# A change to a kernel

A Trainium2 kernel in Tile for eight cores. Each change is traced through the code before it is run; then its result is given, and at the end why.

## The inputs

From the reference program:

~~~python
D_MODEL = 2048
BATCH = 1
SEQ = 512
DEPTH = 1
HEAD_DIM = 128
D_MIX = D_MODEL
D_CONV = D_MIX // 4
D_FOX = (3 * D_MIX) // 8
D_NSA = D_MIX - D_CONV - D_FOX
H_FOX = D_FOX // HEAD_DIM
H_NSA = D_NSA // HEAD_DIM
NSA_KV_HEADS = 2
NSA_GROUP = H_NSA // NSA_KV_HEADS
NSA_KV_DIM = NSA_KV_HEADS * HEAD_DIM
CONV_WIDTH = 3
Q_BLOCK = 128
CMP_LEN = 32
CMP_STRIDE = 16
CMP_HIDDEN = 256
SEL_LEN = 64
SEL_TOPK = 16
WINDOW = 512
REL_BUCKETS = 32
REL_MAX_DIST = 128
NORM_EPS = 1e-6
NEG_BIG = -1e30
FORCED_SCORE = 1e4
N_IN = 4 * D_CONV + 4 * D_FOX + H_FOX + 2 * D_NSA + 6 * NSA_KV_DIM + 3 * H_NSA
kernel_name = "hybrid_conv_fox_nsa_trunk"
_drawn_inputs = setup_float32
def setup_float32(seed: int = 0) -> dict:
    key = jax.random.key(0)
    ks = jax.random.split(key, 18)
    f32 = jnp.float32
    def nrm(k, shape, sc):
        return jax.random.normal(k, shape, f32) * sc
    flat_cmp = CMP_LEN * HEAD_DIM
    return {
        'x': nrm(ks[0], (BATCH, SEQ, D_MODEL), 1.0),
        'c': nrm(ks[1], (BATCH, D_MODEL), 1.0),
        'w_ada': nrm(ks[2], (DEPTH, D_MODEL, 3 * D_MODEL), 0.5 * D_MODEL ** -0.5),
        'b_ada': nrm(ks[3], (DEPTH, 3 * D_MODEL), 0.02),
        'pre_norm': 1.0 + nrm(ks[4], (DEPTH, D_MODEL), 0.05),
        'post_norm': 1.0 + nrm(ks[5], (DEPTH, D_MODEL), 0.05),
        'w_in': nrm(ks[6], (DEPTH, D_MODEL, N_IN), D_MODEL ** -0.5),
        'b_forget': jax.random.uniform(ks[7], (DEPTH, H_FOX), f32, 1.0, 4.0),
        'conv_w': nrm(ks[8], (DEPTH, CONV_WIDTH, D_CONV), CONV_WIDTH ** -0.5),
        'cmp_pe_k': nrm(ks[9], (DEPTH, CMP_LEN, HEAD_DIM), 0.5),
        'cmp_w1_k': nrm(ks[10], (DEPTH, flat_cmp, CMP_HIDDEN), flat_cmp ** -0.5),
        'cmp_w2_k': nrm(ks[11], (DEPTH, CMP_HIDDEN, HEAD_DIM), 2.0 * CMP_HIDDEN ** -0.5),
        'cmp_pe_v': nrm(ks[12], (DEPTH, CMP_LEN, HEAD_DIM), 0.5),
        'cmp_w1_v': nrm(ks[13], (DEPTH, flat_cmp, CMP_HIDDEN), flat_cmp ** -0.5),
        'cmp_w2_v': nrm(ks[14], (DEPTH, CMP_HIDDEN, HEAD_DIM), 2.0 * CMP_HIDDEN ** -0.5),
        'w_out': nrm(ks[15], (DEPTH, D_MIX, D_MODEL), D_MIX ** -0.5),
        'rel_bias': nrm(ks[16], (REL_BUCKETS, H_NSA), 0.5),
    }
def setup_float32(seed=0):
    import zlib
    import numpy as np
    out = dict(_drawn_inputs(seed))
    spreads = {}
    factors = {'post_norm': 3.658, 'cmp_pe_k': 3.112}
    for name, (base, spread) in spreads.items():
        noise = np.random.default_rng([zlib.crc32(name.encode()), seed]).standard_normal(out[name].shape)
        drawn = base * np.exp(spread * noise) if base else spread * noise
        out[name] = __import__('jax').numpy.asarray(drawn.astype(out[name].dtype))
    for name, factor in factors.items():
        out[name] = (out[name] * factor).astype(out[name].dtype)
    return out
def setup_inputs():
    return {k: jnp.asarray(v).astype(jnp.bfloat16) for k, v in setup_float32(0).items()}
~~~

## The kernel

This version passes the check below. Parts that the changes do not touch are left out, as marked.

~~~python
import math
import numpy as np
import concourse.bass as bass
from concourse import mybir
from concourse.kernels.custom_comms.operand import DstId, remote_transfer
from concourse.libnrt import PhysicalAddress, get_dma_mask_from_physical, logical_to_physical_core_id
F32 = mybir.dt.float32
BF = mybir.dt.bfloat16
AF = mybir.ActivationFunctionType
OP = mybir.AluOpType
AX = mybir.AxisListType
GROUP = [list(range(8))]
NEG = -1.0e30
SCALE = 128 ** -0.5
def input_shard_spec():
    c8 = ("core_a", "core_b", "hbm")
    return {
        "x": (None, c8, None),
        "c": (None, c8),
        "w_ada": (None, c8, None),
        "w_out": (None, None, c8),
        "cmp_w1_k": (None, None, ("core_b", "hbm")),
        "cmp_w1_v": (None, None, ("core_b", "hbm")),
    }
ORDER = """
    fc0-11 zt0 fc12-12 zt1 S0 zm0 S1 max0 S2 exp0 max1 fc13-13 zm1 max2 fc14-14 exp1 fc15-15 norm0
    exp2 S3 norm1 cva0 flip0 S4 cvd0 pt0 fc16-16 norm2 fc17-18 max3 fc19-19 max4 mlp exp3 norm3
    fc20-20 pb fc21-22 hth fc23-23 hid flip1 fc24-24 snd_hid pt1 pv0 flip2 exp4 fc25-25 flip3 pt2
    pv1 norm4 fc26-26 pt3 pv2 pv3 flip4 fc27-27 pt4 ckv pv4 fc28-28 kcvc fc29-29 ymF0 fc30-31
    snd_yF0 Sc cva1 cvd1 S5 snd_cv nmc gpart Pdx max5 Pc S6 exp5 czt gp norm5 S7 snd_gp czv pTc
    flip5 PTc S8 max6 cg0 pt5 max7 pvc0 exp6 pv5 ymN0 max8 exp7 oA0-2 S9 gcol norm6 exp8 oA3-3 norm7
    oA4-5 snd_yN0 flip6 snd_yC0 max9 cg1 flip7 pt6 norm8 exp9 pv6 flip8 ymF1 pt7 oA6-7 norm9 oA8-8
    pt8 oA9-9 pv7 flip9 oA10-10 pvc1 pt9 snd_yF1 oA11-11 snd_yC1 pv8 oA12-12 rtab pv9 oA13-14 ymN1
    oA15-17 snd_yN1 oA18-21 sqA0 oA22-25 snd_ssA0 oA26-29 ggm oA30-31 oB0-1 sqA1 oB2-2 ygA0 oB3-5
    snd_ssA1 ygA1 oB6-9 sstA0 oB10-10 powA0 oB11-13 foA0 oB14-17 sqB0 ygB0 oB18-18 p2pA0 oB19-20
    sstA1 oB21-22 powA1 oB23-23 snd_ssB0 oB24-24 foA1 oB25-30 p2pA1 oB31-31 sqB1 ygB1 sstB0 snd_ssB1
    powB0 foB0 p2pB0 sstB1 powB1 foB1 p2pB1
"""
def _bucket(n):
    n = np.maximum(n, 0)
    nf = np.maximum(n, 16).astype(np.float32)
    large = 16 + (np.log(nf / np.float32(16)).astype(np.float32) / np.float32(math.log(8.0))
                  * np.float32(16)).astype(np.int32)
    return np.where(n < 16, n, np.minimum(large, 31))
def _tables():
    import ml_dtypes
# ... lines 47 to 52 left out
    rev = np.eye(32)[::-1]
    def put(blocks):
        t = np.zeros((128, 128))
        for src, dst in blocks:
            t[32 * src:32 * src + 32, 32 * dst:32 * dst + 32] = rev
        return t
    t0 = put([(3, j) for j in range(4)])
# ... lines 60 to 83 left out
def kernel(tc, ins, outs):
# ... lines 85 to 88 left out
    w_ada = ins["w_ada"][0]
    onehot_d, ident_d, tabs_d, percore_d = [nc.inline_tensor(t, name=f"tab{i}") for i, t in enumerate(_tables())]
    def after(inst, other):
        tc.add_manual_dep(inst.ins, other.ins.name,
                          mybir.DependencyInfo(mybir.DependencyClass.Sync, mybir.DependencyReason.DATA),
                          reason="dma order")
        return inst
# ... lines 96 to 100 left out
    ):
        def ct(shape, dt, name, tag=None):
            return cp.tile(shape, dt, name=name, tag=tag or name)
        def mm(shape, dt, name):
            return pp.tile(shape, dt, name=name, tag="mm", bufs=3)
        def ps(shape, dt, name):
            return pp.tile(shape, dt, name=name, tag="s", bufs=3)
        def pt(shape, dt, name):
            return pp.tile(shape, dt, name=name, tag="pt", bufs=2)
        modall = ct([128, 8, 32], F32, "modall")
        gateall = ct([128, 8, 16], F32, "gateall")
        xr = ct([64, 8, 256], BF, "xr")
        xnT = ct([128, 16, 8, 64], BF, "xnT")
        wfg = ct([128, 8, 48], BF, "wfg")
        kvall = ct([128, 8, 3, 512], BF, "kvall")
        fall = ct([6, 2, 8, 32], F32, "fall")
        hidall = ct([64, 8, 62], BF, "hidall")
        qz = ct([128, 8, 192], BF, "qz")
        cv = ct([128, 8, 136], BF, "cv")
        yall = [ct([128, 16, 8, 32], BF, f"yall{i}") for i in range(2)]
        ssall = [ct([128, 9], F32, f"ssall{i}") for i in range(4)]
        fin = [ct([128, 2, 8, 256], BF, f"fin{i}") for i in range(2)]
        dests = [modall, gateall, xr, xnT, wfg, kvall, fall, hidall, qz, cv, *yall, *ssall, *fin]
        w_v = w_in.rearrange("(k p) c -> p k c", p=128)
        wada_v = w_ada.rearrange("(k p) c -> p k c", p=128)
        with tc.collective(replica_groups=GROUP, shared_outs=[d[:] for d in dests], sems=30) as cc:
            sems = iter(cc.sems)
            def send(dst, src, pat, rearr=False):
                s = next(sems)
                kw = {"rearrange": pat} if rearr else {"repeat": pat}
                inc = cc.remote_dma_broadcast_einops(dst, src, remote_sem=s, **kw)
                cc.wait_inc(s, inc, acquire=[dst])
            xo = ct([64, 2048], BF, "xo")
            nc.sync.dma_start(out=xo[:], in_=x[:, :])
            warm = ct([1, 8], F32, "warm")
            nc.vector.memset(warm[:], 0.0)
            ident = ct([128, 128], BF, "ident")
            c2 = ct([2, 128], BF, "c2")
            nc.scalar.dma_start(out=c2[:], in_=ins["c"][0].rearrange("(k p) -> k p", p=128))
            nc.scalar.activation(warm[:], warm[:], AF.Tanh)
            nc.scalar.dma_start(out=ident[:], in_=ident_d[:, :])
            wada = ct([128, 2, 4096], BF, "wada", "big")
            for q in range(4):
                nc.sync.dma_start(out=wada[:, :, 1024 * q:1024 * q + 1024], in_=wada_v[:, :, 1024 * q:1024 * q + 1024])
            rel = ct([33, 7], BF, "rel")
            nc.vector.memset(rel[:], 0.0)
            nc.vector.memset(rel[32:33, :], NEG)
            small = ct([76, 128], BF, "small")
            pid = nc.sync.partition_id()
            pid_v = nc.vector.partition_id()
            pid_g = nc.gpsimd.partition_id()
            wkv = ct([128, 16, 384], BF, "wkv", "t5")
            off_kv = pid * 384 + 2816 + (pid // 4) * 1542
            cuts = [0, 2, 6, 11, 16]
            def load_kv(q):
                k0, k1 = cuts[q], cuts[q + 1]
                return nc.sync.dma_start(out=wkv[:, k0:k1, :], in_=w_v[:, k0:k1, bass.ds(off_kv, 384)])
            onehot = ct([33, 800], BF, "onehot")
            load_kv(0)
            load_kv(1)
            nc.sync.dma_start(out=onehot[:], in_=onehot_d[:, bass.ds(224 - pid * 32, 800)])
            th = ct([2, 128], F32, "th")
            nc.scalar.activation(th[:], c2[:], AF.Tanh, scale=0.5)
            cs = ct([2, 128], BF, "cs")
            nc.vector.scalar_tensor_tensor(cs[:], th[:], 1.0, c2[:], OP.add, OP.mult)
            bf6 = ct([6, 1], BF, "bf6")
            def small_loads():
                nc.scalar.dma_start(out=small[0:48, :], in_=ins["b_ada"][0].rearrange("(r p) -> r p", p=128))
                nc.scalar.dma_start(out=small[48:64, :], in_=ins["pre_norm"][0].rearrange("(r p) -> r p", p=128))
                nc.scalar.dma_start(out=small[64:76, :], in_=ins["conv_w"][0].rearrange("j (k p) -> (j k) p", p=128))
                nc.scalar.dma_start(out=rel[0:32, 0:6], in_=ins["rel_bias"][:, :])
                nc.scalar.dma_start(out=bf6[:], in_=ins["b_forget"].rearrange("o h -> h o"))
            neghalf = ct([128, 4], F32, "neghalf")
            nc.gpsimd.memset(neghalf[:], -0.5)
            sq = ct([64, 2048], BF, "sq", "t2")
            ss = ct([64, 2], F32, "ss")
            nc.scalar.activation(sq[:, 0:1024], xo[:, 0:1024], AF.Square, accum_out=ss[:, 0:1])
            small_loads()
            nc.vector.scalar_tensor_tensor(sq[:, 1024:2048], xo[:, 1024:2048], 1.0, xo[:, 1024:2048], OP.mult, OP.mult, accum_out=ss[:, 1:2])
            ms = ct([64, 1], F32, "ms")
            nc.vector.tensor_tensor(ms[:], ss[:, 0:1], ss[:, 1:2], OP.add)
            nc.vector.tensor_scalar(ms[:], ms[:], 1.0 / 2048, 1e-6, OP.mult, OP.add)
            rs = ct([64, 1], F32, "rs")
            nc.gpsimd.tensor_tensor(rs[:], ms[:], neghalf[0:64, 0:1], OP.pow)
            pct = pt([128, 2], BF, "pct")
            nc.tensor.transpose(pct[:], cs[:], ident[0:2, 0:2])
# ... lines 187 to 189 left out
            def ada_mm(t0, t1):
                for t in range(t0, t1):
                    for k in range(2):
                        nc.tensor.matmul(pmod[:, t:t + 1], wada[:, k, t * 128:(t + 1) * 128], cT[:, k:k + 1],
                                         start=t == 0 and k == 0, stop=k == 1, skip_group_check=True)
            pwarm = mm([128, 512], F32, "pwarm")
            def spin(n):
                for _ in range(n):
                    nc.tensor.matmul(pwarm[:], ident[:], wada[:, 0, 0:512], start=True, stop=True)
            ada_mm(0, 16)
            xn = ct([64, 2048], BF, "xn", "t4")
# ... lines 201 to 208 left out
            def send_x(q):
                k0, k1 = cuts[q], cuts[q + 1]
                send(xnT[:, k0:k1], xoT[:, k0:k1], "R p t f -> S p t R f")
# ... lines 212 to 235 left out
            vd = nc.dram_tensor("vd", [7, 800], BF)
# ... lines 237 to 249 left out
            FX = ct([128, 768], BF, "FX")
            bx = ct([128, 2, 512], BF, "bx")
            by = ct([64, 2, 512], BF, "by")
            for a in range(2):
                o = 256 * (1 - a)
                nc.sync.dma_start(out=bx[:, a], in_=bass.AP(vd, 800 + o, [[800, 4], [1, 32], [1, 512]]))
                nc.sync.dma_start(out=by[:, a], in_=bass.AP(vd, o, [[4000, 2], [1, 32], [1, 512]]))
            nc.sync.dma_start(out=FX[96:128, 0:512], in_=bass.AP(vd, 800 * 6, [[1, 32], [1, 512]]))
            nc.sync.dma_start(out=FX[96:128, 512:768], in_=bass.AP(vd, 800 * 6 + 256, [[1, 32], [1, 256]]))
            tabs = ct([128, 8, 128], BF, "tabs")
            nc.sync.dma_start(out=tabs[:].rearrange("p a f -> p (a f)"), in_=tabs_d[:, :])
            wco = ct([128, 2, 16, 256], BF, "wco", "big")
            wcv = wco[:, 0]
            wo = wco[:, 1]
            pe = ct([64, 128], BF, "pe")
            nc.sync.dma_start(out=pe[0:32, :], in_=ins["cmp_pe_k"][0])
            nc.sync.dma_start(out=pe[32:64, :], in_=ins["cmp_pe_v"][0])
            def load_cv(q):
                return nc.sync.dma_start(out=wcv[:, 8 * q:8 * q + 8], in_=w_v[:, 8 * q:8 * q + 8, bass.ds(pid * 256, 256)])
            load_cv(0)
            w1 = ct([128, 32, 64], BF, "w1", "t1")
            w2 = ct([64, 2, 4, 128], BF, "w2")
            nc.sync.dma_start(out=w2[:, 0], in_=ins["cmp_w2_k"][0].rearrange("(r h) d -> h r d", h=64))
            nc.sync.dma_start(out=w2[:, 1], in_=ins["cmp_w2_v"][0].rearrange("(r h) d -> h r d", h=64))
            cvs = ct([128, 8, 2, 2, 34], BF, "cvs")
            nc.gpsimd.memset(cvs[:, 0, :, 0, 0:2], 0.0)
            nc.gpsimd.memset(FX[0:96, :], 0.0)
            zero6 = ct([6, 512], F32, "zero6")
            nc.gpsimd.memset(zero6[:], 0.0)
            G = ct([128, 2, 5], F32, "G")
            nc.gpsimd.memset(G[:], 1.0)
            for i in range(4):
                nc.gpsimd.memset(ssall[i][:, 8:9], 1e-6)
            Gc = ct([128, 2, 2], F32, "Gc")
            nc.gpsimd.memset(Gc[:], 0.0)
            kcv = ct([128, 2, 544], BF, "kcv")
            hT = xnT[:].rearrange("p k r f -> p k (r f)")
            kvs = ct([128, 3, 512], BF, "kvs", "t4")
            pk = [mm([128, 512], F32, f"pk{t}") for t in range(3)]
            def kv_mm(k, t):
                nc.tensor.matmul(pk[t][:], wkv[:, k, t * 128:(t + 1) * 128], hT[:, k], start=k == 0, stop=k == 15)
            for k in range(16):
                shift, scale = ash[:, k:k + 1], ash[:, 16 + k:17 + k]
                if k % 4 == 3:
                    nc.scalar.activation(hT[:, k], hT[:, k], AF.Identity, bias=shift, scale=scale)
                else:
                    nc.vector.tensor_scalar(hT[:, k], hT[:, k], scale, shift, OP.mult, OP.add)
                if k == 2:
                    pace = ct([128, 1], BF, "pace")
                    nc.gpsimd.tensor_copy(pace[:], hT[:, 2, 0:1])
                    send_x(3)
                    send(wfg[:], wfgo[:].rearrange("p j c -> p (j c)"), "R p f -> S p R f")
                if k < 12:
                    for t in range(3):
# ... lines 304 to 308 left out
            for a in range(2):
                nc.gpsimd.tensor_copy(how[:, :, a], hT[:, :, bass.ds(256 * a + pid_g * 32, 32)])
            kts = [wp.tile([128, 512], BF, name="kt", tag="kt", bufs=3) for _ in range(3)]
            nc.scalar.copy(kts[0][:], pk[0][:])
# ... lines 313 to 320 left out
            fa = ct([6, 64], F32, "fa")
            nc.scalar.activation(fa[:], fz[:], AF.Abs)
            fe = ct([6, 64], F32, "fe")
            nc.scalar.activation(fe[:], fa[:], AF.Exp, scale=-1.0)
            pg = pt([64, 18], F32, "pg")
            for k in range(16):
                nc.tensor.matmul(pg[:], how[:, k].rearrange("p a f -> p (a f)"), wfgk[:, k, 6:24], start=k == 0, stop=k == 15)
            gt = ct([64, 18], F32, "gt")
            nc.scalar.activation(gt[:], pg[:], AF.Tanh, scale=0.5)
            fl = ct([6, 64], F32, "fl")
            nc.scalar.activation(fl[:], fe[:], AF.Ln, bias=1.0)
            nc.scalar.activation(warm[:], warm[:], AF.Tanh)
            qzs = ct([128, 8, 3, 2, 32], BF, "qzs", "t3")
            def kv_form(t):
                pn_ = pt([128, 512], BF, "pnat")
                for b in range(4):
                    nc.tensor.transpose(pn_[:, b * 128:(b + 1) * 128], kts[t][:, b * 128:(b + 1) * 128], ident[:])
                nc.vector.tensor_scalar(kts[t][:], kts[t][:], percore[:, 4 + t:5 + t], None, OP.mult)
                return nc.vector.scalar_tensor_tensor(kvs[:, t], pn_[:], percore[:, t:t + 1], kts[t][:], OP.mult, OP.add)
            def kv_send(t):
                send(kvall[:, :, t], kvs[:, t], "R p f -> S p R f")
            def qz_mm(pq, t, ks):
                for k in ks:
                    nc.tensor.matmul(pq[:], wqz[:, k, t * 128:(t + 1) * 128], hT[:, k], start=k == 0, stop=k == 15)
            def qz_evac(pq, t):
                v = pq[:].rearrange("p (a s f) -> p s a f", a=2, s=8)
                nc.scalar.activation(qzs[:, 0:4, t], v[:, 0:4], AF.Copy, scale=percore[:, 7:8])
                return nc.vector.tensor_scalar(qzs[:, 4:8, t], v[:, 4:8], percore[:, 7:8], None, OP.mult)
            xc = ct([128, 4, 256], BF, "xc")
            pn = ct([128, 256], BF, "pn")
            wadag = ct([128, 2, 2048], BF, "wadag", "t5")
            pq = ps([128, 512], F32, "pq")
            qz_mm(pq, 0, range(0, 2))
            kv_form(0)
            kv_send(0)
            gs = ct([64, 18], F32, "gs")
            nc.vector.tensor_scalar(gs[:], gt[:], 0.5, 0.5, OP.mult, OP.add)
            gso = ct([64, 18], F32, "gso")
            nc.vector.tensor_scalar(gso[:], gs[:], percore[0:64, 3:4], None, OP.mult)
# ... lines 360 to 362 left out
            nc.vector.tensor_tensor(fs[:].rearrange("p a f -> p (a f)"), fl[:], fm[:], OP.subtract)
            send(fall[:], fs[:], "R p t f -> S p t R f")
            qz_mm(pq, 0, range(2, 8))
            kv_form(1)
            kv_send(1)
            qz_mm(pq, 0, range(8, 12))
            kv2_i = kv_form(2)
            kv_send(2)
            after(load_cv(1), kv2_i)
            send(xr[:], xo[:].rearrange("p (s f) -> p s f", s=8), "R p S f -> S p R f", rearr=True)
            qz_mm(pq, 0, range(12, 16))
            qz_evac(pq, 0)
            ppe = pt([128, 64], BF, "ppe")
            nc.tensor.transpose(ppe[:], pe[:], ident[0:64, 0:64])
            for g in range(2):
                nc.vector.tensor_copy(kcv[:, g, 512:544], ppe[:, bass.ds((pid_v // 4) * 32, 32)])
            kv = kvall[:].rearrange("p r t f -> p (r t) f")
            for a in range(2):
                rows = slice(32 * a, 32 * a + 32)
                for j, (m0, c0) in enumerate([(2, 4), (2, 5), (1, 1), (1, 2)]):
                    nc.gpsimd.tensor_copy(G[32 * j:32 * j + 32, a, m0:m0 + 3], gs[rows, c0:c0 + 13:6])
                    nc.gpsimd.tensor_copy(Gc[32 * j:32 * j + 32, a, 0:1], gso[rows, 3 + 3 * j:4 + 3 * j])
                for j in range(2):
                    nc.gpsimd.tensor_copy(Gc[32 * j:32 * j + 32, a, 1:2], gso[rows, 15 * j:15 * j + 1])
            pq = ps([128, 512], F32, "pq")
            qz_mm(pq, 1, range(16))
            cum = ct([6, 512], F32, "cum")
            nc.vector.tensor_tensor_scan(cum[:], fall[:].rearrange("p a r f -> p (a r f)"), zero6[:], 0.0, OP.add, OP.add)
            r1 = ct([6, 512], F32, "r1")
            nc.vector.tensor_copy(FX[0:6, 0:512], cum[:])
            nc.vector.tensor_tensor(r1[:], cum[:], FX[0:6, 0:512], OP.subtract)
            nc.vector.tensor_copy(FX[32:38, 0:512], r1[:])
            nc.vector.tensor_tensor(r1[:], r1[:], FX[32:38, 0:512], OP.subtract)
            nc.vector.tensor_copy(FX[64:70, 0:512], r1[:])
            nc.vector.tensor_copy(FX[0:96, 512:768], FX[0:96, 0:256])
            qz_evac(pq, 1)
            pq = ps([128, 512], F32, "pq")
            qz_mm(pq, 2, range(16))
            nc.vector.tensor_copy(kcv[:, :, 0:512], kv[:, bass.ds(12 + (pid_v // 4) * 2, 2), :])
            qz_i = qz_evac(pq, 2)
            for i in range(2):
                nc.scalar.copy(xc[64 * i:64 * i + 64], xr[:].rearrange("p (b i) f -> p i b f", i=2)[:, i])
            send(qz[:], qzs[:].rearrange("p s t a f -> p s (t a f)"), "R p S f -> S p R f", rearr=True)
            qzv = qz[:].rearrange("p r (t f) -> p (r t) f", t=3)
            after(nc.sync.dma_start(out=w1[:], in_=ins["cmp_w1_k"][0].rearrange("(l d) h -> d l h", d=128), cond=pid < 4), qz_i)
            nc.sync.dma_start(out=w1[:], in_=ins["cmp_w1_v"][0].rearrange("(l d) h -> d l h", d=128), cond=pid >= 4)
            nc.sync.dma_start(out=wadag[:], in_=wada_v[:, :, 4096:6144])
            nc.sync.dma_start(out=pn[:], in_=ins["post_norm"][:, bass.ds(pid * 256, 256)].to_broadcast([128, 256]))
            pcs = [None, None]
            def conv_mm(n):
                t, k = divmod(n, 16)
                if k == 0:
                    pcs[t] = mm([128, 512], F32, "pc")
                nc.tensor.matmul(pcs[t][:], wcv[:, k, t * 128:(t + 1) * 128], hT[:, k], start=k == 0, stop=k == 15)
            def conv_evac_a(t):
                nc.scalar.copy(cvs[:, 0:4, t, :, 2:34], pcs[t][:].rearrange("p (a s f) -> p s a f", a=2, s=8)[:, 0:4])
            def conv_evac_v(t):
                pcv = pcs[t][:].rearrange("p (a s f) -> p a s f", a=2, s=8)
                nc.vector.tensor_copy(cvs[:, 4:8, t, :, 2:34], pcv.rearrange("p a s f -> p s a f")[:, 4:8])
                nc.vector.tensor_copy(cvs[:, 1:8, t, 0, 0:2], pcv[:, 0, 0:7, 30:32])
                nc.vector.tensor_copy(cvs[:, 1:8, t, 1, 0:2], pcv[:, 1, 0:7, 30:32])
                nc.vector.tensor_copy(cvs[:, 0, t, 1, 0:2], pcv[:, 0, 7, 30:32])
            def conv_send():
                send(cv[:], cvs[:].rearrange("p s t a f -> p s (t a f)"), "R p S f -> S p R f", rearr=True)
            cvv = cv[:].rearrange("p r (t a f) -> p (r t) a f", t=2, a=2)
            zt = ct([128, 12, 64], BF, "zt")
            sz = ct([128, 12, 64], BF, "sz")
            zin = [qzv[:, 6:12], qzv[:, 18:24]]
            def z_tanh(i):
                nc.scalar.activation(zt[:, 6 * i:6 * i + 6], zin[i], AF.Tanh, scale=0.5)
            def z_silu(i):
                nc.gpsimd.tensor_scalar(zt[:, 6 * i:6 * i + 6], zt[:, 6 * i:6 * i + 6], 0.5, 0.5, OP.mult, OP.add)
                nc.gpsimd.tensor_tensor(sz[:, 6 * i:6 * i + 6], zt[:, 6 * i:6 * i + 6], zin[i], OP.mult)
# ... lines 436 to 441 left out
            def fx(a, w):
                return FX[:, 512:512 + w] if a == 0 else FX[:, 0:w]
            def stage_scores(n):
# ... lines 445 to 447 left out
                R = 32 * len(us)
                S = st[n]["S"] = ps([128, w], F32, "S")
# ... lines 450 to 457 left out
            def rows_of(n):
                return 64 if seq[n][1] == 4 else 128
            def stage_max(n):
                R = rows_of(n)
                nm = st[n]["nm"] = wp.tile([128, 1], F32, name="nm", tag="nm", bufs=4)
                nc.vector.tensor_reduce(nm[0:R], st[n]["S"][0:R], AX.X, OP.max, negate=True)
            def stage_exp(n):
                a, i = seq[n]
                R = rows_of(n)
                w = 256 if a == 0 else 512
                P = st[n]["P"] = wp.tile([128, 512], BF, name="P", tag="P", bufs=3)
                sm = st[n]["sm"] = wp.tile([128, 1], F32, name="sm", tag="sm", bufs=4)
                nc.scalar.activation(P[0:R, 0:w], st[n]["S"][0:R], AF.Exp, bias=st[n]["nm"][0:R], accum_out=sm[0:R])
            def stage_norm(n):
                a, i = seq[n]
                R = rows_of(n)
                w = 256 if a == 0 else 512
                rc = wp.tile([128, 1], F32, name="rc", tag="rc", bufs=4)
                nc.vector.reciprocal(rc[0:R], st[n]["sm"][0:R])
                P = st[n]["P"]
                nc.vector.tensor_scalar(P[0:R, 0:w], P[0:R, 0:w], rc[0:R], G[0:R, a, i:i + 1], OP.mult, OP.mult)
            def stage_flip(n):
                a, i = seq[n]
                R = rows_of(n)
                nb = 2 if a == 0 else 4
                pT = st[n]["pT"] = pt([128, 4, 128], BF, "pT")
                P = st[n]["P"]
                for b in range(nb):
                    nc.tensor.transpose(pT[:, b, 0:R], P[0:R, b * 128:(b + 1) * 128], ident[0:R, 0:R])
            def stage_pt(n):
                R = rows_of(n)
                nb = 2 if seq[n][0] == 0 else 4
                PT = st[n]["PT"] = wp.tile([128, 4, 128], BF, name="PT", tag="PT", bufs=3)
                nc.scalar.copy(PT[:, 0:nb, 0:R], st[n]["pT"][:, 0:nb, 0:R])
            def pv_mm(a, dst, lhsT, rhs):
                nc.tensor.matmul(dst, lhsT, rhs, start=not po_open[a], stop=True, skip_group_check=True)
                po_open[a] = True
            def stage_pv(n):
                a, i = seq[n]
                nb = 2 if a == 0 else 4
                PT = st[n]["PT"]
# ... lines 499 to 501 left out
                for b in range(nb):
                    if i in (2, 3):
                        h = us[0][1]
                        for br in range(2):
                            pv_mm(a, po[a][:, 6 + h:8 + h], kv[:, 18 + 4 * br + h // 3, b * 128:(b + 1) * 128],
                                  PT[:, b].rearrange("p (x y f) -> p y x f", x=2, y=2)[:, br])
                    else:
                        for j, (kind, h, br) in enumerate(us):
                            vt = 6 + h if kind == "f" else 18 + 4 * br + h // 3
                            pv_mm(a, po[a][:, h if kind == "f" else 6 + h], kv[:, vt, b * 128:(b + 1) * 128], PT[:, b, 32 * j:32 * j + 32])
            def pv_cmp(a):
                for (xx, j0, h, nh) in [(0, 0, 1, 2), (0, 2, 3, 2), (1, 0, 0, 1), (1, 1, 5, 1)]:
                    pv_mm(a, po[a][:, 6 + h:6 + h + nh], vc[:, h // 3], PTc[:, a, xx, 32 * j0:32 * j0 + 32 * nh])
            def y_mul(a, h0, h1):
                nc.vector.tensor_tensor(yT[:, a, 4 + h0:4 + h1], po[a][:, h0:h1], sz[:, h0:h1, 32 * a:32 * a + 32], OP.mult)
            def y_send(a, t0, t1):
                send(yall[a][:, t0:t1], yT[:, a, t0:t1], "R p t f -> S p t R f")
            py = {}
            order = [list(range(4, 16)) + list(range(4)), list(range(4, 10)) + list(range(4)) + list(range(10, 16))]
            def out_mm(a, n):
                b, i = divmod(n, 16)
                if i == 0:
                    py[a, b] = mm([128, 256], F32, f"py{a}{b}")
                t = order[a][i]
                nc.tensor.matmul(py[a, b][:], yall[a][:, t, 4 * b:4 * b + 4].rearrange("p r f -> p (r f)"), wo[:, t],
                                 start=i == 0, stop=i == 15)
            yg = [ct([128, 2, 256], F32, "yg0", "cum"), ct([128, 2, 256], F32, "yg1", "r1")]
            jk = ct([128, 4, 256], BF, "jk")
            ssl = [ct([128, 1], F32, f"ssl{i}") for i in range(4)]
            sst = [ct([128, 1], F32, f"sst{i}") for i in range(4)]
            rst = [ct([128, 1], F32, f"rst{i}") for i in range(4)]
            ov = out[0].rearrange("(b p) (r f) -> p b r f", p=128, r=8)
            def square(a, b):
                nc.scalar.activation(jk[:, 2 * a + b], py[a, b][:], AF.Square, scale=2048 ** -0.5, accum_out=ssl[2 * a + b][:])
            def send_sum(a, b):
                send(ssall[2 * a + b][:, 0:8], ssl[2 * a + b][:], "R p f -> S p (R f)")
            def gate_y(a, b):
                nc.vector.tensor_tensor(yg[a][:, b], py[a, b][:], gg[:], OP.mult)
            def add_sums(a, b):
                nc.vector.tensor_reduce(sst[2 * a + b][:], ssall[2 * a + b][:], AX.X, OP.add)
            def root(a, b):
                nc.scalar.activation(rst[2 * a + b][:], sst[2 * a + b][:], AF.Sqrt)
            def root_table():
                nc.scalar.activation(warm[:], warm[:], AF.Sqrt)
            def finish(a, b):
                nc.vector.reciprocal(rst[2 * a + b][:], rst[2 * a + b][:])
                nc.vector.scalar_tensor_tensor(fin[a][:, b, 0], yg[a][:, b], rst[2 * a + b][:], xc[:, 2 * a + b], OP.mult, OP.add)
            def store(a, b):
                nc.sync.dma_start(out=ov[:, 2 * a + b], in_=fin[a][:, b], cond=pid == 0)
            def send_first(*blocks):
                ss = [next(sems) for _ in blocks]
                for arm in tc.SwitchCoreId([mybir.EngineType.Pool]):
                    rank = arm.logical % 8
                    chip = [logical_to_physical_core_id(arm.logical - rank + r, arm.node_id_4, trn_type="TRN2") for r in range(8)]
                    pa = PhysicalAddress.from_phys(chip[0])
                    if rank > 0:
                        for s, (a, b) in zip(ss, blocks):
                            cc.remote_dma_fused([remote_transfer(
                                dst_ids=[DstId(rid=pa.rid, pnc=pa.pnc)], remote_sem=s.sem, src=fin[a][:, b, 0], dst=fin[a][:, b, rank],
                                dma_engine_mask=get_dma_mask_from_physical(chip[rank], chip[0]))])
                    else:
                        total = sum(get_dma_mask_from_physical(c, chip[0]).bit_count() for c in chip[1:])
                        for s, (a, b) in zip(ss, blocks):
                            cc.wait_inc(s, total, acquire=[fin[a][:, b, 1:8]])
            cm = {}
            def mlp():
                ph = cm["ph"] = pt([64, 2, 33], F32, "ph")
                for l in range(32):
                    nc.tensor.matmul(ph[:], w1[:, l], kcv[:, :, l:l + 513:16], start=l == 0, stop=l == 31)
            pb = ct([64, 2], F32, "pb")
            hth = ct([64, 2, 31], F32, "hth")
            hb = ct([64, 2, 31], F32, "hb")
            hid = ct([64, 62], BF, "hid")
            def mlp_bias():
                nc.vector.tensor_copy(pb[:, 0:1], cm["ph"][:, 0, 32:33])
                nc.vector.tensor_scalar(pb[:, 1:2], pb[:, 0:1], 0.5, None, OP.mult)
            def mlp_tanh():
                nc.scalar.activation(hth[:], cm["ph"][:, :, 0:31], AF.Tanh, bias=pb[:, 1:2], scale=0.5)
            def mlp_hid():
                nc.vector.tensor_scalar(hb[:], cm["ph"][:, :, 0:31], pb[:, 0:1], None, OP.add)
                hid_i = nc.vector.scalar_tensor_tensor(hid[:].rearrange("p (g n) -> p g n", g=2), hth[:], 1.0, hb[:], OP.add, OP.mult)
                after(nc.sync.dma_start(out=wo, in_=ins["w_out"][0].rearrange("(k p) c -> p k c", p=128)), hid_i)
            kc = ct([128, 62], BF, "kc")
            vc = ct([31, 2, 128], BF, "vc")
            PTc = ct([31, 2, 2, 128], BF, "PTc")
            def cmp_kv():
                pkv = cm["pkv"] = pt([128, 318], F32, "pkv")
                for r in range(4):
                    nc.tensor.matmul(pkv[:, 0:62], w2[:, 0, r], hidall[:, r], start=r == 0, stop=r == 3, skip_group_check=True)
                for g in range(2):
                    for r in range(4):
                        nc.tensor.matmul(pkv[0:31, 62 + 128 * g:190 + 128 * g], hidall[:, 4 + r, g * 31:g * 31 + 31], w2[:, 1, r],
                                         start=False, stop=r == 3, skip_group_check=True)
            def cmp_copy():
                nc.vector.tensor_scalar(kc[:], cm["pkv"][:, 0:62], 0.5, None, OP.mult)
                nc.vector.tensor_scalar(vc[:].rearrange("p g d -> p (g d)"), cm["pkv"][0:31, 62:318], 0.5, None, OP.mult)
            def cmp_scores():
                Sc = cm["Sc"] = pt([128, 2, 2, 31], F32, "Sc")
                for a in range(2):
                    nc.tensor.matmul(Sc[:, a, 0], tabs[:, 6], bx[:, a, 31:512:16], start=a == 0, stop=False, skip_group_check=True)
                    nc.tensor.matmul(Sc[:, a, 1], tabs[0:64, 7], by[:, a, 31:512:16], start=False, stop=False, skip_group_check=True)
                    for xx, j, h in [(0, 0, 1), (0, 1, 2), (0, 2, 3), (0, 3, 4), (1, 0, 0), (1, 1, 5)]:
                        nc.tensor.matmul(Sc[32 * j:32 * j + 32, a, xx], qzv[:, 12 + h, 32 * a:32 * a + 32], kc[:, (h // 3) * 31:(h // 3) * 31 + 31],
                                         start=False, stop=True, tile_position=(0, 32 * j), skip_group_check=True)
# ... lines 606 to 609 left out
            def cmp_max():
                s4 = cm["Sc"][:].rearrange("p a x n -> p (a x) n")
                nc.vector.tensor_reduce(nmc[:], s4, AX.X, OP.max)
                nc.vector.tensor_tensor(Pd[:], s4, nmc[:].unsqueeze(2).to_broadcast([128, 4, 31]), OP.subtract)
            def cmp_exp():
                nc.scalar.activation(Pd[:], Pd[:], AF.Exp)
            def cmp_norm():
                nc.vector.tensor_reduce(smc[:], Pd[:], AX.X, OP.add)
                nc.vector.reciprocal(smc[:], smc[:])
                nc.vector.tensor_tensor(smc[:], smc[:], Gc[:].rearrange("p a x -> p (a x)"), OP.mult)
                nc.vector.tensor_tensor(Pc[:], Pd[:], smc[:].unsqueeze(2).to_broadcast([128, 4, 31]), OP.mult)
            def cmp_flip():
                pTc = cm["pTc"] = pt([31, 4, 128], BF, "pTc")
                for t in range(4):
                    nc.tensor.transpose(pTc[:, t], Pc[:, t], ident[:])
            def cmp_pt():
                nc.scalar.copy(PTc[:].rearrange("p a x f -> p (a x) f"), cm["pTc"][:])
# ... lines 627 to 630 left out
            def conv_gate_t():
                nc.scalar.activation(czt[:], cvv[:, 12:16, :, 2:34], AF.Tanh, scale=0.5)
            def conv_gate_v():
                nc.vector.scalar_tensor_tensor(czt[:], czt[:], 1.0, cvv[:, 12:16, :, 2:34], OP.add, OP.mult)
                nc.vector.scalar_tensor_tensor(czt[:], czt[:], 0.5, cvv[:, 4:8, :, 2:34], OP.mult, OP.mult)
            def conv_gate(a):
                nc.gpsimd.tensor_tensor(cy[:, :, a], cvv[:, 8:12, a], cvv[:, 0:4, a], OP.mult)
                for j in range(3):
                    wj = cw[:, j, :].unsqueeze(2).to_broadcast([128, 4, 32])
                    dst = cz if j == 0 else cz2
                    nc.gpsimd.tensor_tensor(dst[:, :, a], cy[:, :, a, j:j + 32], wj, OP.mult)
                    if j:
                        nc.gpsimd.tensor_tensor(cz[:, :, a], cz[:, :, a], cz2[:, :, a], OP.add)
                nc.gpsimd.tensor_tensor(yT[:, a, 0:4], czt[:, :, a], cz[:, :, a], OP.mult)
            gg = ct([128, 256], F32, "gg")
            gd = nc.dram_tensor("gd", [2, 128], F32)
            gp = ct([128, 16], F32, "gp")
            def gate_part():
                pgc = cm["pgc"] = pt([128, 16], F32, "pgc")
                for t in range(16):
                    for k in range(2):
                        nc.tensor.matmul(pgc[:, t:t + 1], wadag[:, k, t * 128:(t + 1) * 128], cT[:, k:k + 1],
                                         start=t == 0 and k == 0, stop=k == 1, skip_group_check=True)
            def gate_bias():
                nc.vector.tensor_tensor(gp[:], cm["pgc"][:], sc[:, 32:48], OP.add)
            gcol = ct([128, 2], F32, "gcol")
            def gate_row():
                nc.vector.tensor_reduce(gcol[:], gateall[:, :, bass.ds(pid_v * 2, 2)].rearrange("p r t -> p t r"), AX.X, OP.add)
                nc.sync.dma_start(out=gd.rearrange("t p -> p t"), in_=gcol[:])
                nc.sync.dma_start(out=gg[:], in_=gd.rearrange("t p -> (t p)").unsqueeze(0).to_broadcast([128, 256]))
            def gate_norm():
                nc.gpsimd.tensor_tensor(gg[:], gg[:], pn[:], OP.mult)
            def send_y(a, t0, t1):
                return lambda: y_send(a, t0, t1)
            def y_prod(a, h0, h1):
                return lambda: y_mul(a, h0, h1)
            fns = {
                "fc": conv_mm, "cva": conv_evac_a, "cvd": conv_evac_v, "snd_cv": conv_send,
                "zt": z_tanh, "zm": z_silu,
                "S": stage_scores, "max": stage_max, "exp": stage_exp, "norm": stage_norm,
                "flip": stage_flip, "pt": stage_pt, "pv": stage_pv,
                "mlp": mlp, "pb": mlp_bias, "hth": mlp_tanh, "hid": mlp_hid,
                "snd_hid": lambda: send(hidall[:], hid[:], "R p f -> S p R f"),
                "ckv": cmp_kv, "kcvc": cmp_copy, "Sc": cmp_scores, "nmc": cmp_max, "Pdx": cmp_exp,
                "Pc": cmp_norm, "pTc": cmp_flip, "PTc": cmp_pt, "pvc": pv_cmp,
                "gpart": gate_part, "gp": gate_bias, "snd_gp": lambda: send(gateall[:], gp[:], "R p f -> S p R f"),
                "gcol": gate_row, "ggm": gate_norm,
                "ymF0": y_prod(0, 0, 6), "ymF1": y_prod(1, 0, 6), "ymN0": y_prod(0, 6, 12), "ymN1": y_prod(1, 6, 12),
                "snd_yF0": send_y(0, 4, 10), "snd_yF1": send_y(1, 4, 10), "snd_yN0": send_y(0, 10, 16),
                "snd_yN1": send_y(1, 10, 16), "snd_yC0": send_y(0, 0, 4), "snd_yC1": send_y(1, 0, 4),
                "czt": conv_gate_t, "czv": conv_gate_v, "cg": conv_gate,
                "rtab": root_table, "oA": lambda n: out_mm(0, n), "oB": lambda n: out_mm(1, n),
            }
            for a, half in enumerate("AB"):
                for key, fn in [("sq", square), ("yg", gate_y), ("snd_ss", send_sum), ("sst", add_sums), ("pow", root), ("fo", finish)]:
                    fns[key + half] = lambda b, fn=fn, a=a: fn(a, b)
                fns["p2p" + half] = lambda b, a=a: [send_first((a, b)), store(a, b)]
            for word in ORDER.split():
                if word in fns:
                    fns[word]()
                    continue
                name = word.rstrip("0123456789-")
                lo, _, hi = word[len(name):].partition("-")
                for n in range(int(lo), int(hi or lo) + 1):
                    fns[name](n)
~~~

## The check

Each version is built for the chip and then run in the instruction-level simulator with its race detector on. The run must end, and the outputs must be finite and agree with the reference within bounds. A version can fail by a data race, a semaphore race, a deadlock, NaN or inf, wrong values, a read of memory that it has not written, or a refusal by the build. The simulator fills memory that was never written with NaN and refuses most reads of bytes that still belong to an earlier tile. Tile gives a tile its slot at its first write; tiles of one tag take their slots in the order in which the code first writes them, while other ready work may be reordered; a deadlock over slots is found when the kernel is built.

## Change 1, to the kernel above

~~~diff
--- before.py
+++ after.py
@@ -30,11 +30,10 @@
     snd_yF0 Sc cva1 cvd1 S5 snd_cv nmc gpart Pdx max5 Pc S6 exp5 czt gp norm5 S7 snd_gp czv pTc
     flip5 PTc S8 max6 cg0 pt5 max7 pvc0 exp6 pv5 ymN0 max8 exp7 oA0-2 S9 gcol norm6 exp8 oA3-3 norm7
     oA4-5 snd_yN0 flip6 snd_yC0 max9 cg1 flip7 pt6 norm8 exp9 pv6 flip8 ymF1 pt7 oA6-7 norm9 oA8-8
-    pt8 oA9-9 pv7 flip9 oA10-10 pvc1 pt9 snd_yF1 oA11-11 snd_yC1 pv8 oA12-12 rtab pv9 oA13-14 ymN1
-    oA15-17 snd_yN1 oA18-21 sqA0 oA22-25 snd_ssA0 oA26-29 ggm oA30-31 oB0-1 sqA1 oB2-2 ygA0 oB3-5
-    snd_ssA1 ygA1 oB6-9 sstA0 oB10-10 powA0 oB11-13 foA0 oB14-17 sqB0 ygB0 oB18-18 p2pA0 oB19-20
-    sstA1 oB21-22 powA1 oB23-23 snd_ssB0 oB24-24 foA1 oB25-30 p2pA1 oB31-31 sqB1 ygB1 sstB0 snd_ssB1
-    powB0 foB0 p2pB0 sstB1 powB1 foB1 p2pB1
+    pt8 oA9-9 pv7 flip9 oA10-10 pvc1 pt9 snd_yF1 oA11-11 snd_yC1 pv8 oA12-12 rtab pv9 oA13-14 ymN1 oA15-17 snd_yN1
+    oA18-21 sqA0 oA22-29 ggm ygA0 p2pA0 oA30-31 oB0-1 sqA1 ygA1 p2pA1 oB2-17 sqB0 sstA0 powA0 rcA0 fdA0 faA0 fbA0 fpA0 feA0 ftA0
+    stA0 suA0 svA0 ygB0 p2pB0 oB18-31 sstA1 powA1 rcA1 fdA1 sqB1 faA1 fbA1 feA1 ygB1 p2pB1 ftA1 fpA1 stA1 svA1 suA1
+    sstB0 powB0 rcB0 fdB0 faB0 fbB0 fpB0 feB0 ftB0 stB0 svB0 suB0 sstB1 powB1 rcB1 faB1 fbB1 fdB1 fpB1 feB1 ftB1 stB1 svB1 suB1
 """
 def _bucket(n):
     n = np.maximum(n, 0)
@@ -109,7 +108,6 @@
             return pp.tile(shape, dt, name=name, tag="pt", bufs=2)
         modall = ct([128, 8, 32], F32, "modall")
         gateall = ct([128, 8, 16], F32, "gateall")
-        xr = ct([64, 8, 256], BF, "xr")
         xnT = ct([128, 16, 8, 64], BF, "xnT")
         wfg = ct([128, 8, 48], BF, "wfg")
         kvall = ct([128, 8, 3, 512], BF, "kvall")
@@ -119,8 +117,9 @@
         cv = ct([128, 8, 136], BF, "cv")
         yall = [ct([128, 16, 8, 32], BF, f"yall{i}") for i in range(2)]
         ssall = [ct([128, 9], F32, f"ssall{i}") for i in range(4)]
-        fin = [ct([128, 2, 8, 256], BF, f"fin{i}") for i in range(2)]
-        dests = [modall, gateall, xr, xnT, wfg, kvall, fall, hidall, qz, cv, *yall, *ssall, *fin]
+        xall = ct([128, 4, 2048], BF, "xall")
+        ygall = xnT[:].rearrange("p k r f -> p (k r f)").rearrange("p (q r f) -> p q r f", q=4, r=8)
+        dests = [modall, gateall, xnT, wfg, kvall, fall, hidall, qz, cv, *yall, *ssall, xall]
         w_v = w_in.rearrange("(k p) c -> p k c", p=128)
         wada_v = w_ada.rearrange("(k p) c -> p k c", p=128)
         with tc.collective(replica_groups=GROUP, shared_outs=[d[:] for d in dests], sems=30) as cc:
@@ -145,6 +144,7 @@
             rel = ct([33, 7], BF, "rel")
             nc.vector.memset(rel[:], 0.0)
             nc.vector.memset(rel[32:33, :], NEG)
+            nc.vector.memset(xall[:, 3].bitcast(F32), 0.0)
             small = ct([76, 128], BF, "small")
             pid = nc.sync.partition_id()
             pid_v = nc.vector.partition_id()
@@ -172,6 +172,8 @@
                 nc.scalar.dma_start(out=bf6[:], in_=ins["b_forget"].rearrange("o h -> h o"))
             neghalf = ct([128, 4], F32, "neghalf")
             nc.gpsimd.memset(neghalf[:], -0.5)
+            for q in range(3):
+                nc.gpsimd.memset(xall[:, q].bitcast(F32), 0.0)
             sq = ct([64, 2048], BF, "sq", "t2")
             ss = ct([64, 2], F32, "ss")
             nc.scalar.activation(sq[:, 0:1024], xo[:, 0:1024], AF.Square, accum_out=ss[:, 0:1])
@@ -279,7 +281,7 @@
             G = ct([128, 2, 5], F32, "G")
             nc.gpsimd.memset(G[:], 1.0)
             for i in range(4):
-                nc.gpsimd.memset(ssall[i][:, 8:9], 1e-6)
+                nc.gpsimd.memset(ssall[i][:], 1e-6)
             Gc = ct([128, 2, 2], F32, "Gc")
             nc.gpsimd.memset(Gc[:], 0.0)
             kcv = ct([128, 2, 544], BF, "kcv")
@@ -346,7 +348,23 @@
                 v = pq[:].rearrange("p (a s f) -> p s a f", a=2, s=8)
                 nc.scalar.activation(qzs[:, 0:4, t], v[:, 0:4], AF.Copy, scale=percore[:, 7:8])
                 return nc.vector.tensor_scalar(qzs[:, 4:8, t], v[:, 4:8], percore[:, 7:8], None, OP.mult)
-            xc = ct([128, 4, 256], BF, "xc")
+            def send_first(parts):
+                ss = [next(sems) for _ in parts]
+                for arm in tc.SwitchCoreId([mybir.EngineType.Pool]):
+                    rank = arm.logical % 8
+                    chip = [logical_to_physical_core_id(arm.logical - rank + r, arm.node_id_4, trn_type="TRN2") for r in range(8)]
+                    pa = PhysicalAddress.from_phys(chip[0])
+                    if rank > 0:
+                        for s, (src, slot, _) in zip(ss, parts):
+                            cc.remote_dma_fused([remote_transfer(
+                                dst_ids=[DstId(rid=pa.rid, pnc=pa.pnc)], remote_sem=s.sem, src=src, dst=slot(rank),
+                                dma_engine_mask=get_dma_mask_from_physical(chip[rank], chip[0]))])
+                    else:
+                        total = sum(get_dma_mask_from_physical(c, chip[0]).bit_count() for c in chip[1:])
+                        for s, (_, _, slots) in zip(ss, parts):
+                            cc.wait_inc(s, total, acquire=slots)
+            def send_rows():
+                send_first([(xo[:], lambda r: xall[64 * (r % 2):64 * (r % 2) + 64, r // 2], [xall[64:128, 0], xall[:, 1:4]])])
             pn = ct([128, 256], BF, "pn")
             wadag = ct([128, 2, 2048], BF, "wadag", "t5")
             pq = ps([128, 512], F32, "pq")
@@ -369,7 +387,7 @@
             kv2_i = kv_form(2)
             kv_send(2)
             after(load_cv(1), kv2_i)
-            send(xr[:], xo[:].rearrange("p (s f) -> p s f", s=8), "R p S f -> S p R f", rearr=True)
+            send_rows()
             qz_mm(pq, 0, range(12, 16))
             qz_evac(pq, 0)
             ppe = pt([128, 64], BF, "ppe")
@@ -400,8 +418,7 @@
             qz_mm(pq, 2, range(16))
             nc.vector.tensor_copy(kcv[:, :, 0:512], kv[:, bass.ds(12 + (pid_v // 4) * 2, 2), :])
             qz_i = qz_evac(pq, 2)
-            for i in range(2):
-                nc.scalar.copy(xc[64 * i:64 * i + 64], xr[:].rearrange("p (b i) f -> p i b f", i=2)[:, i])
+            nc.sync.dma_start(out=xall[0:64, 0], in_=xo[:])
             send(qz[:], qzs[:].rearrange("p s t a f -> p s (t a f)"), "R p S f -> S p R f", rearr=True)
             qzv = qz[:].rearrange("p r (t f) -> p (r t) f", t=3)
             after(nc.sync.dma_start(out=w1[:], in_=ins["cmp_w1_k"][0].rearrange("(l d) h -> d l h", d=128), cond=pid < 4), qz_i)
@@ -525,44 +542,34 @@
                 t = order[a][i]
                 nc.tensor.matmul(py[a, b][:], yall[a][:, t, 4 * b:4 * b + 4].rearrange("p r f -> p (r f)"), wo[:, t],
                                  start=i == 0, stop=i == 15)
-            yg = [ct([128, 2, 256], F32, "yg0", "cum"), ct([128, 2, 256], F32, "yg1", "r1")]
             jk = ct([128, 4, 256], BF, "jk")
-            ssl = [ct([128, 1], F32, f"ssl{i}") for i in range(4)]
-            sst = [ct([128, 1], F32, f"sst{i}") for i in range(4)]
-            rst = [ct([128, 1], F32, f"rst{i}") for i in range(4)]
-            ov = out[0].rearrange("(b p) (r f) -> p b r f", p=128, r=8)
-            def square(a, b):
-                nc.scalar.activation(jk[:, 2 * a + b], py[a, b][:], AF.Square, scale=2048 ** -0.5, accum_out=ssl[2 * a + b][:])
-            def send_sum(a, b):
-                send(ssall[2 * a + b][:, 0:8], ssl[2 * a + b][:], "R p f -> S p (R f)")
-            def gate_y(a, b):
-                nc.vector.tensor_tensor(yg[a][:, b], py[a, b][:], gg[:], OP.mult)
-            def add_sums(a, b):
-                nc.vector.tensor_reduce(sst[2 * a + b][:], ssall[2 * a + b][:], AX.X, OP.add)
-            def root(a, b):
-                nc.scalar.activation(rst[2 * a + b][:], sst[2 * a + b][:], AF.Sqrt)
+            sst = [ct([128, 1], F32, f"sst{q}") for q in range(4)]
+            rst = [ct([128, 1], F32, f"rst{q}") for q in range(4)]
+            ov = out[0].rearrange("(q p) c -> p q c", p=128)
+            ygc = ygall.rearrange("p q r f -> p q (r f)")
+            def square(q):
+                nc.scalar.activation(jk[:, q], py[divmod(q, 2)][:], AF.Square, scale=2048 ** -0.5, accum_out=ssall[q][:, 0:1])
+            def gate_y(q):
+                nc.vector.tensor_tensor(ygall[:, q, 0], py[divmod(q, 2)][:], gg[:], OP.mult)
+            def send_block(q):
+                send_first([(ssall[q][:, 0:1], lambda r: ssall[q][:, r:r + 1], [ssall[q][:, 1:8]]),
+                            (ygall[:, q, 0], lambda r: ygall[:, q, r], [ygall[:, q, 1:8]])])
+            def add_sums(q):
+                nc.vector.tensor_reduce(sst[q][:], ssall[q][:], AX.X, OP.add)
+            def root(q):
+                nc.scalar.activation(rst[q][:], sst[q][:], AF.Sqrt)
             def root_table():
                 nc.scalar.activation(warm[:], warm[:], AF.Sqrt)
-            def finish(a, b):
-                nc.vector.reciprocal(rst[2 * a + b][:], rst[2 * a + b][:])
-                nc.vector.scalar_tensor_tensor(fin[a][:, b, 0], yg[a][:, b], rst[2 * a + b][:], xc[:, 2 * a + b], OP.mult, OP.add)
-            def store(a, b):
-                nc.sync.dma_start(out=ov[:, 2 * a + b], in_=fin[a][:, b], cond=pid == 0)
-            def send_first(*blocks):
-                ss = [next(sems) for _ in blocks]
-                for arm in tc.SwitchCoreId([mybir.EngineType.Pool]):
-                    rank = arm.logical % 8
-                    chip = [logical_to_physical_core_id(arm.logical - rank + r, arm.node_id_4, trn_type="TRN2") for r in range(8)]
-                    pa = PhysicalAddress.from_phys(chip[0])
-                    if rank > 0:
-                        for s, (a, b) in zip(ss, blocks):
-                            cc.remote_dma_fused([remote_transfer(
-                                dst_ids=[DstId(rid=pa.rid, pnc=pa.pnc)], remote_sem=s.sem, src=fin[a][:, b, 0], dst=fin[a][:, b, rank],
-                                dma_engine_mask=get_dma_mask_from_physical(chip[rank], chip[0]))])
-                    else:
-                        total = sum(get_dma_mask_from_physical(c, chip[0]).bit_count() for c in chip[1:])
-                        for s, (a, b) in zip(ss, blocks):
-                            cc.wait_inc(s, total, acquire=[fin[a][:, b, 1:8]])
+            def invert(q):
+                nc.vector.reciprocal(rst[q][:], rst[q][:])
+            def norm_add(q, c0):
+                nc.vector.scalar_tensor_tensor(xall[:, q, c0:c0 + 512], ygc[:, q, c0:c0 + 512], rst[q][:], xall[:, q, c0:c0 + 512], OP.mult, OP.add)
+            def norm_scale(q, c0):
+                nc.scalar.activation(ygc[:, q, c0:c0 + 512], ygc[:, q, c0:c0 + 512], AF.Copy, scale=rst[q][:])
+            def add_x(eng, q, c0):
+                eng.tensor_tensor(xall[:, q, c0:c0 + 512], ygc[:, q, c0:c0 + 512], xall[:, q, c0:c0 + 512], OP.add)
+            def store(q, c0, c1):
+                nc.sync.dma_start(out=ov[:, q, c0:c1], in_=xall[:, q, c0:c1], cond=pid == 0)
             cm = {}
             def mlp():
                 ph = cm["ph"] = pt([64, 2, 33], F32, "ph")
@@ -681,10 +688,13 @@
                 "czt": conv_gate_t, "czv": conv_gate_v, "cg": conv_gate,
                 "rtab": root_table, "oA": lambda n: out_mm(0, n), "oB": lambda n: out_mm(1, n),
             }
-            for a, half in enumerate("AB"):
-                for key, fn in [("sq", square), ("yg", gate_y), ("snd_ss", send_sum), ("sst", add_sums), ("pow", root), ("fo", finish)]:
-                    fns[key + half] = lambda b, fn=fn, a=a: fn(a, b)
-                fns["p2p" + half] = lambda b, a=a: [send_first((a, b)), store(a, b)]
+            for key, fn in [("sq", square), ("yg", gate_y), ("p2p", send_block), ("sst", add_sums), ("pow", root), ("rc", invert),
+                            ("fd", lambda q: norm_add(q, 0)), ("fe", lambda q: norm_add(q, 512)),
+                            ("fa", lambda q: norm_scale(q, 1536)), ("fb", lambda q: norm_scale(q, 1024)),
+                            ("ft", lambda q: add_x(nc.vector, q, 1024)), ("fp", lambda q: add_x(nc.gpsimd, q, 1536)),
+                            ("st", lambda q: store(q, 0, 1024)), ("su", lambda q: store(q, 1024, 1536)), ("sv", lambda q: store(q, 1536, 2048))]:
+                fns[key + "A"] = fn
+                fns[key + "B"] = lambda b, fn=fn: fn(2 + b)
             for word in ORDER.split():
                 if word in fns:
                     fns[word]()
~~~

### Trace

1. Diff hunks in order.
 - ORDER tail: the `snd_ss`/`fo` words go; `rc`, `fd`, `fa`, `fb`, `fp`, `fe`, `ft`, `st`, `su`, `sv` come in.
 - Tiles: `xr`, `fin`, `xc`, `yg`, `ssl` go; `xall` [128,4,2048] BF comes; `ygall` becomes a view of `xnT`.
 - Memsets: `xall[:, 3]` on Vector, `xall[:, 0..2]` on Pool, and all nine columns of `ssall`.
 - `send_first` moves up and takes (src, slot, acquired slots). `send_rows` replaces the `xr` broadcast, and a sync DMA fills `xall[0:64, 0]`.
 - The tail: `square` accumulates into `ssall[q][:, 0:1]`, `gate_y` writes `ygall[:, q, 0]`, `send_block` sends both to core 0, and core 0 normalises, adds and stores 2048 columns.
 - The table of functions is rebuilt for q = 2a+b.

2. Names and words. `"fdA0".rstrip("0123456789-")` gives `fdA`, `"p2pB1"` gives `p2pB`; both are keys. `fn=fn` binds each B lambda, and B adds 2. Each of the four blocks has sq, yg, p2p, sst, pow, rc, fd, fa, fb, fp, fe, ft, st, su, sv once. The `oA` ranges end 15-17, 18-21, 22-29, 30-31; `oB` has 0-1, 2-17, 18-31. All 32 of each are present, and sqA0 comes after oA15, sqA1 after oA31, sqB0 after oB15, sqB1 after oB31.

3. Semaphores and space. Five semaphores are drawn per removed set: one for `xr`, four for sums, four for `fin`, nine in all. The new text draws one in `send_rows` and two in each of four `send_block` calls, nine again, so the budget of 30 sees no change. Space per partition: 4096 + 16384 + 2048 bytes go, 16384 come. It shrinks.

4. Shapes. `xnT` holds 16*8*64 = 8192 elements; q, r, f = 4*8*256 = 8192. Rank 1 sends `xo[:]` [64,2048] to `xall[64:128, 0]`, rank 4 to `xall[0:64, 2]`, rank 7 to `xall[64:128, 3]`. Token 64r+p is 128*(r//2) + 64*(r%2) + p, which is the row order of the removed `xc` copy and of `ov`. Rank r's columns land at r*256 in `ygc`, matching the removed `(r f)` store. The values are in place.

5. Do all 2048 columns get a final value before a store? `fd` covers 0:512, `fe` 512:1024, `fb` then `ft` 1024:1536, `fa` then `fp` 1536:2048. Each `st` follows fd and fe, each `su` follows ft, each `sv` follows fp in the order, and they share `xall` bytes that Tile tracks. Closed.

6. Sums. Column 8 holds 1e-6, column 0 the local sum, columns 1..7 come from ranks 1..7. On core 0 the reduction gives the mean square plus 1e-6. On another core the seven columns stay 1e-6, so `Sqrt` and the reciprocal remain finite. The removed `ssl` was never zeroed before `accum_out`, so that output overwrites its target and the 1e-6 in column 0 is not added. The eight-rank total is right where it is stored.

7. Unwritten reads on cores 1..7. `ygall` slots 1..7 there hold modulated `hT`, finite; `xall` was zeroed on all four q before, and `xall[0:64, 0]` is then filled by `nc.sync.dma_start(out=xall[0:64, 0], in_=xo[:])`. Nothing reads NaN. Their stores are gated by `cond=pid == 0`.

8. Can ranks 1..7 overwrite core 0's `xnT` while core 0's PE still reads it? The middle case is rank 4, block 0: it writes `ygall[:, 0, 4]` in core 0. Rank 4 must first finish `py[0,0]`, which reads `yall[0]` tiles 0..3, the conv shares of ranks 0..3 from `conv_gate(0)`. That reads `cv`, received from core 0's `conv_send`, whose source `cvs` is copied from both `pcs` tiles, so after fc31 on core 0. Core 0's `qz_mm` reads precede the `qz` send by the same kind of chain, and the `how` copies precede `fall` through the forget path. The last `hT` reader is therefore ordered before the remote write. Core 0's own `gate_y` write touches slot 0 only and Tile sees the view. Closed by `conv_send`.

9. Can a rank's `send_rows` land before core 0's memset of `xall`? This is a write against a write, with data dependence on `xo` alone. In written order, rank r's Pool first does the `pace` copy of `hT[:, 2, 0:1]`, the `how` copies and the sends of `kvs`, all needing `xnT` from core 0. Core 0's `xnT` send needs `rs`, made by Pool's `pow` after three Pool memsets, reading `ms`, made on Vector after the memset of `xall[:, 3]`. The Trainium skill's engine notes state strict FIFO queues for VectorE and GpSimd, and a GpSimd instruction completes only when all eight cores have, each taking its share in order. So `pow` done implies the Pool memsets done.

10. Could `send_rows` be scheduled earlier on Pool, as `xo` is ready at once? Then step 9's chain would be lost. The `pace` copy only makes sense if a Pool send written after it stays behind it, and the removed `send(xr[:]...)` stood in the same place. How far a `SwitchCoreId` block can move is not printed; a doubt remains, not a found fault.

11. Deadlock: core 0's Pool waits in `send_rows` for seven ranks, whose earlier Pool work needs only sends core 0 issued before. At `p2pA0`, `snd_yN1` and all other y sends are already written before, so peers can reach their blocks. `ggm` stands before `ygA0`, and before `p2pA0` on Pool. PSUM tag `mm` with three slots: `py11`, first written at oB16, takes the slot of `py00`, released by sqA0 and ygA0; neither waits on oB. No cycle.

12. Local aliasing in flight: `send_block` reads slot 0 (columns 0:256) while `norm_scale` writes only columns 1024 and up, slots 4..7. On core 0 those follow `wait_inc(... acquire=slots)`. Two transfers use separate semaphores, each waited for the full `total`.

13. Operand legality. `gate_y` has one PSUM input. `add_x` on Pool is SBUF only. All two-input operands of the new ops start at partition 0. `xall[:, q].bitcast(F32)` covers 4096 bytes as 1024 words. Reductions accumulate in F32. The Trainium skill on ScalarE says cheap functions such as copy sit in every table set, so `AF.Copy` after `Sqrt` is safe. Legal.

14. Forecast: no fault is established. The riskiest new access is the remote write into `xall` against core 0's zeroing memsets, closed by the `pow` that makes `rs` and by the kv sends that stand before `send_rows()`; the reuse of `xnT` is closed by `conv_send`. What is left is a possible data race should the Pool order move. A pass is expected.

Verdict before the run: it passes the check (chance of passing: 75 in 100).

### Result

The version passed the check.

## Why change 1 passed

A near version read memory that it had not written, or went out of bounds:

~~~text
concourse.bass_interp.WorkerFailure: Worker process crashed during simulation: 2 (exit code 1), 3 (exit code 1), 4 (exit code 1), 5 (exit code 1), 6 (exit code 1), 7 (exit code 1), 8 (exit code 1)
Worker 2 raised RuntimeError: Attempt to read data for sbuf tensor ssall0_116 (id: 17) accessed memory that's partially uninitialized
(The other workers' errors are in this exception's `raised`, and on stderr.)
~~~

From that version to this one:

~~~diff
--- before.py
+++ after.py
@@ -145,4 +145,5 @@
             nc.vector.memset(rel[:], 0.0)
             nc.vector.memset(rel[32:33, :], NEG)
+            nc.vector.memset(xall[:, 3].bitcast(F32), 0.0)
             small = ct([76, 128], BF, "small")
             pid = nc.sync.partition_id()
@@ -172,4 +173,6 @@
             neghalf = ct([128, 4], F32, "neghalf")
             nc.gpsimd.memset(neghalf[:], -0.5)
+            for q in range(3):
+                nc.gpsimd.memset(xall[:, q].bitcast(F32), 0.0)
             sq = ct([64, 2048], BF, "sq", "t2")
             ss = ct([64, 2], F32, "ss")
@@ -279,5 +282,5 @@
             nc.gpsimd.memset(G[:], 1.0)
             for i in range(4):
-                nc.gpsimd.memset(ssall[i][:, 8:9], 1e-6)
+                nc.gpsimd.memset(ssall[i][:], 1e-6)
             Gc = ct([128, 2, 2], F32, "Gc")
             nc.gpsimd.memset(Gc[:], 0.0)
~~~

Only core 0 receives the sums: in `send_first` ranks above 0 write `slot(rank)` on core 0 alone, yet every core runs `add_sums`, which reads all nine columns of `ssall[q]`. On a peer the only other writer is `square`, into column 0. Columns 1 to 7 therefore hold data there only because of `nc.gpsimd.memset(ssall[i][:], 1e-6)`. The near version's memset wrote just `[:, 8:9]`. Its message names `ssall0_116` as partially uninitialized and lists workers 2 to 8, likely the seven peers.

The `xall` memsets do the same for `norm_add` and `add_x`, which on a peer would read rows nobody sent. The near run stopped at `ssall0`, so a version missing only those memsets was not run. `ygall` needs none: it is a view of `xnT`, written on every core.

The wider memsets overlap core 0's remotely written bytes. A peer's `ssall` write follows its `square` of output products that need core 0's y sends. The order likely rests on that chain. The rule that a read of unwritten bytes fails comes from the check and the message.

The trace in hindsight. The forecast was right. Steps 6 and 7 decided it: they found the peers' `ssall` columns and `xall` rows filled by the memsets, which is what the near version lacked.

Step 11 is false: "core 0's Pool waits in `send_rows` for seven ranks". `cc.wait_inc` here only declares the count; Pool is not held, and core 0's later accesses to the acquired parts of `xall` wait.

Step 3 opens with a false count, "Five semaphores are drawn per removed set"; the nine it then adds up is right, and nine are drawn in the new text.

Step 9 tested the memset against the remote write for `xall` only; the widened `ssall` memset raises the same question and was left unasked. Its link from the `xnT` send to `rs` runs through left-out lines. Step 10's doubt about Pool order is settled for this build in the simulator, not on a chip.

To carry over. When a broadcast becomes a send to one core but every core still runs the reader, check that the other cores write every byte it reads, and that an added fill is ordered before the remote write.
